# A change to a kernel

A Trainium2 kernel in Tile. Each change is traced through the code before it is run; then its result is given, and at the end why.

## The inputs

From the reference program:

~~~python
D_MODEL = 1024
BATCH = 1
SEQ = 256
DEPTH = 2
EPS = 1e-6
D_FF = -(-8 * D_MODEL // (3 * 256)) * 256
POOL_WINDOWS = (2, 4, 8, 16)
POOL_WIDTH = D_MODEL // 2
POOL_GROUP = POOL_WIDTH // len(POOL_WINDOWS)
HGRN_HEADS = 4
HGRN_DK = 128
HGRN_DV = (D_MODEL // 2) // HGRN_HEADS
HGRN_CHUNK = 64
HGRN_KW = HGRN_HEADS * HGRN_DK
HGRN_VW = HGRN_HEADS * HGRN_DV
HYB_IN = POOL_WIDTH + 2 * HGRN_KW + 2 * HGRN_VW
HYB_OUT = POOL_WIDTH + HGRN_VW
DIL_GROUPS = ((128, 1), (512, 4), (2048, 16))
ATT_HEADS_PER_GROUP = 8
ATT_HEAD_DIM = 64
ATT_GROUP_WIDTH = ATT_HEADS_PER_GROUP * ATT_HEAD_DIM
N_ATT_HEADS = len(DIL_GROUPS) * ATT_HEADS_PER_GROUP
ATT_QKV = 3 * len(DIL_GROUPS) * ATT_GROUP_WIDTH
ATT_OUT = ATT_GROUP_WIDTH
REL_BUCKETS = 32
REL_MAX_DIST = 2048
N_HYB = (DEPTH + 1) // 2
N_ATT = DEPTH // 2
D_MIX = D_MODEL
FOX_HEADS = 8
FOX_HEAD_DIM = 64
FOX_WIDTH = FOX_HEADS * FOX_HEAD_DIM
Q_BLOCK = 128
S5_WIDTH = D_MIX - FOX_WIDTH
S5_GROUP = 16
S5_STATE = 64
def setup_inputs(seed=0):
    out = dict(first_inputs(seed))
    for name, value in second_inputs(seed + 1).items():
        if name != "x":
            out[name + "_2"] = value
    return out
def setup_inputs(seed=0):
    import zlib
    import numpy as np
    out = dict(_drawn_inputs(seed))
    spreads = {}
    factors = {'s5_a_re_2': 64.0,
     's5_a_im_2': 33.464,
     's5_log_dt_2': 41.136,
     's5_b_re_2': 40.496,
     's5_b_im_2': 38.424,
     's5_c_re_2': 51.176,
     's5_c_im_2': 43.112,
     's5_b_glu_2': 52.529,
     'mlstm_conv_b_2': 27.375,
     'mlstm_i_bias_2': 36.987,
     'moe_b_group_2': 22.079,
     'moe_b_expert_2': 26.955}
    for name, (base, spread) in spreads.items():
        noise = np.random.default_rng([zlib.crc32(name.encode()), seed]).standard_normal(out[name].shape)
        drawn = base * np.exp(spread * noise) if base else spread * noise
        out[name] = jnp.asarray(drawn.astype(out[name].dtype))
    for name, factor in factors.items():
        out[name] = (out[name] * factor).astype(out[name].dtype)
    return out
~~~

## The kernel

This version passes the check below. Parts that the changes do not touch are left out, as marked.

~~~python
import math
from contextlib import ExitStack
import numpy as np
import concourse.bass as bass
import concourse.tile as tile
from concourse import mybir
F32 = mybir.dt.float32
F32R = mybir.dt.float32r
BF = mybir.dt.bfloat16
U32 = mybir.dt.uint32
I32 = mybir.dt.int32
AF = mybir.ActivationFunctionType
# ... lines 13 to 23 left out
UNIT = 1024
# ... lines 25 to 73 left out
    P = np.zeros((128, 4, 3, 128), np.float32)
    for g, w in enumerate((2, 4, 8, 16)):
        for s0 in range(2):
# ... lines 77 to 95 left out
def pack(inputs):
    I = {k: _f32(v) for k, v in inputs.items()}
# ... lines 98 to 110 left out
        u.append(form_a(np.concatenate([a, b], axis=2).reshape(1024, 2 * D_FF)))
# ... lines 112 to 168 left out
    cw = I["mlstm_conv_w_2"][0].reshape(4, 2, 8, 128).transpose(3, 2, 1, 0)
# ... lines 170 to 190 left out
class K:
    def __init__(self, tc, a, out, ctx):
        self.tc, self.nc, self.a, self.out = tc, tc.nc, a, out
        nc = self.nc
        E = ctx.enter_context
        self.con = E(tc.tile_pool(name="con", bufs=1))
        self.rawp = E(tc.tile_pool(name="raw", bufs=6))
        self.spl = E(tc.tile_pool(name="spl", bufs=4))
        self.res = E(tc.tile_pool(name="res", bufs=1))
        self.sm = E(tc.tile_pool(name="sm", bufs=2))
        self.tmp = E(tc.tile_pool(name="tmp", bufs=2))
# ... lines 202 to 206 left out
        self.plan = []
        self.ready = []
# ... lines 209 to 212 left out
        self.ident = cm[:, 0:128]
# ... lines 214 to 220 left out
    def later(self):
        st = ExitStack()
# ... lines 223 to 225 left out
    def nm(self, s):
        self.n += 1
        return f"{s}_{self.n}"
    def raw(self, name, i):
        t = self.rawp.tile([128, UNIT], F32, tag="raw", name=self.nm("raw"))
# ... lines 231 to 247 left out
    AHEAD = 2
    def prepare(self):
        nc = self.nc
        name, i = self.plan.pop(0)
        r = self.raw(name, i)
        hi = self.spl.tile([128, UNIT], F32R, tag="whi", name=self.nm("whi"))
        lo = self.spl.tile([128, UNIT], F32R, tag="wlo", name=self.nm("wlo"))
        nc.scalar.copy(hi, r)
        e = nc.gpsimd if (name, i) in self.early else nc.vector
        e.tensor_tensor(lo, r, hi.bitcast(F32), op=ALU.subtract)
        self.ready.append(((name, i), hi, lo))
    def split(self, name, i):
        while self.plan and len(self.ready) <= self.AHEAD:
            self.prepare()
        key, hi, lo = self.ready.pop(0)
# ... lines 263 to 266 left out
    def plan_of(st):
        R = range
        if st == 0:
            return ([("hyb_fq", i) for i in R(8)] + [("hyb_uv", i) for i in R(8)] + [("hyb_g", i) for i in R(4)]
                    + [("hyb_out", i) for i in R(8)])
        if st in (1, 3):
            l = st // 2
            o = [[("ffn_in", l * 44 + 2 * j), ("ffn_in", l * 44 + 2 * j + 1), ("ffn_out", l * 22 + j - 1)] for j in R(22)]
            return o[0][:2] + sum(o[1:], []) + [("ffn_out", l * 22 + 21)]
        if st == 2:
            return [("att_v", i) for i in R(12)] + [("att_qk", i) for i in R(24)] + [("att_out", i) for i in R(4)]
        if st == 4:
            return ([("ev_u", i) for i in R(4)] + [("ev_v", i) for i in R(4)] + [("ev_qk", i) for i in R(8)]
                    + [("ev_out", i) for i in R(4)] + [("s5_glu", i) for i in R(2)]
                    + [("ev_out", i) for i in R(4, 8)])
        if st == 6:
            return ([("od_qk", i) for i in R(16)] + [("od_v", i) for i in R(8)] + [("od_o", i) for i in R(8)]
                    + [("od_out", i) for i in R(8)])
        return []
    def split_act(self, hi, lo, src, eng=None):
        nc = self.nc
        nc.scalar.copy(hi, src)
        (eng or nc.vector).tensor_tensor(lo, src, hi.bitcast(F32), op=ALU.subtract)
    def psw(self, name="pw"):
        return self.pw.tile([128, 512], F32, tag="w", name=self.nm(name))
    def pso(self, name="po"):
        return self.po.tile([128, 512], F32, tag="o", name=self.nm(name))
    def proj_b(self, act, name, u0, nk, ps):
        nc = self.nc
        hi, lo = act
        for kk in range(nk):
            wh, wl = self.split(name, u0 + kk)
            for k2 in range(2):
                k = kk * 2 + k2
                first = (k == 0)
# ... lines 302 to 308 left out
    def proj_a(self, act, name, u, o):
        nc = self.nc
        hi, lo = act
# ... lines 312 to 317 left out
    def proj_a2(self, act, name, u, ps=None):
# ... lines 319 to 328 left out
        wh = self.tmp.tile([128, 256], F32R, tag="swh", name=self.nm("swh"), bufs=1)
# ... lines 330 to 332 left out
    def small_a(self, act, w, nm_):
        nc = self.nc
        hi, lo = act
        wh, wl = w
        ps = self.psw(nm_)
# ... lines 338 to 344 left out
    def act_tiles(self):
        hi = self.res.tile([128, 8, 256], F32R, tag="hTh", name=self.nm("hTh"))
        lo = self.res.tile([128, 8, 256], F32R, tag="hTl", name=self.nm("hTl"))
        return hi, lo
    def feat(self, act, t, src, r, s8):
        nc = self.nc
        hi, lo = act
# ... lines 352 to 355 left out
        for q in range(2):
# ... lines 357 to 368 left out
            ks = slice(q * 4, q * 4 + 4)
# ... lines 370 to 373 left out
    def rsqrt(self, vh):
        V = self.nc.vector
# ... lines 376 to 378 left out
        V.tensor_scalar(t.bitcast(I32), vh.bitcast(I32), 1, None, op0=ALU.logical_shift_right)
# ... lines 380 to 406 left out
    def first_norm(self, i):
        act = self.act_tiles()
        s8, ab, _ = self.mods[i]
        for t in range(2):
            r = self.rms_of(self.halves(self.x[t]))
            u = self.tmp.tile([128, D], F32, tag="big", name=self.nm("xa"), bufs=2)
# ... lines 413 to 415 left out
    def join(self, ps, i, nxt):
        nc = self.nc
        act = self.act_tiles()
        gp = self.mods[i][2]
        us, rs = [], []
        for t in range(2):
            u = self.tmp.tile([128, D], F32, tag="big", name=self.nm("pay"), bufs=2)
# ... lines 423 to 429 left out
        for t in range(2):
# ... lines 431 to 434 left out
            if nxt:
                s8, ab, _ = self.mods[i + 1]
# ... lines 437 to 458 left out
    def modulation(self, i, nbs=range(6)):
# ... lines 460 to 462 left out
        for nb in nbs:
# ... lines 464 to 483 left out
            if nb < 2:
                pt = self.psw("modt")
# ... lines 486 to 492 left out
                    s8 = self.sm.tile([8, 128], F32, tag="s8", name=self.nm("s8"))
# ... lines 494 to 506 left out
    def ffn(self, act, l, hook=None):
        nc = self.nc
        ps = [[self.pso("fo") for n in range(2)] for t in range(2)]
        with self.tc.tile_pool(name=f"ff{l}", bufs=2) as P:
# ... lines 511 to 543 left out
    def out_proj(self, ps, yact, name, ks, nk):
        yh, yl = yact
        for k in ks:
            self.down(ps, (yh[:, k, :], yl[:, k, :]), name, k, k == 0, k == nk - 1)
    def y_tiles(self):
        yh = self.res.tile([128, 8, 256], F32R, tag="yh", name=self.nm("yh"))
        yl = self.res.tile([128, 8, 256], F32R, tag="yl", name=self.nm("yl"))
        return yh, yl
    def hybrid(self, act):
        nc, tc, a = self.nc, self.tc, self.a
        with tc.tile_pool(name="hy", bufs=1) as P:
            yact = self.y_tiles()
            yh, yl = yact
            M = P.tile([128, 9, 128], F32R, name="hM")
            for i0, i1 in ((0, 8), (8, 9)):
                Mr = self.rawp.tile([128, i1 - i0, 128], F32, tag="raw", name=self.nm("raw"))
# ... lines 560 to 590 left out
            for u in range(2):
# ... lines 592 to 602 left out
                for h in range(2):
                    c = slice(h * 256, h * 256 + 256)
                    hd = u * 2 + h
# ... lines 606 to 614 left out
                for t in range(2):
                    pt = self.psw("hlt")
# ... lines 617 to 627 left out
            def levels(t, g, hp):
# ... lines 629 to 631 left out
                for hh in range(2):
                    h = 2 * hp + hh
                    hs = slice(h * 128, (h + 1) * 128)
# ... lines 635 to 695 left out
            for g in range(4):
                gs = slice(g * 128, (g + 1) * 128)
# ... lines 698 to 715 left out
            for t in range(2):
                po = self.psw("ho")
                for h in range(4):
                    hs = slice(h * 128, (h + 1) * 128)
# ... lines 720 to 726 left out
                for h in range(4):
                    hs = slice(h * 128, (h + 1) * 128)
                    nc.scalar.activation(sq[:, hs], po[:, hs], AF.Square, accum_out=ssq[:, t, h:h + 1])
                r = self.rstd_of(ssq[:, t, :], 1.0 / 128, EPS)
                pt = self.psw("hot")
                for h in range(4):
                    hs = slice(h * 128, (h + 1) * 128)
# ... lines 734 to 752 left out
        ps = self.psw("arb")
# ... lines 754 to 758 left out
    def dilated(self, act):
        nc, tc, a = self.nc, self.tc, self.a
        with tc.tile_pool(name="at", bufs=1) as P:
            yact = self.y_tiles()
            yh, yl = yact
# ... lines 764 to 782 left out
            for pr in range(4):
# ... lines 784 to 794 left out
                for hh in range(2):
                    slot = pr * 2 + hh
                    PT = P.tile([128, 2, 3, 256], F32, tag="apt", name=self.nm("apt"), bufs=2)
                    for t in range(2):
# ... lines 799 to 829 left out
                        for s in range(t + 1):
                            pt = self.psw("apt")
# ... lines 832 to 844 left out
    def ln_setup(self, i):
        nc = self.nc
        gr = self.res.tile([128, D], F32, tag="gp", name=self.nm("lngr"), bufs=2)
        br = self.res.tile([128, D], F32, tag="gp", name=self.nm("lnbr"), bufs=2)
        nc.sync.dma_start(out=gr, in_=self.a["ln_g"][i:i + 1, :].to_broadcast([128, D]))
        nc.sync.dma_start(out=br, in_=self.a["ln_b"][i:i + 1, :].to_broadcast([128, D]))
        b8 = self.sm.tile([8, 128], F32, tag="s8", name=self.nm("lnb8"))
        nc.sync.dma_start(out=b8, in_=self.a["ln_b"][i].rearrange("(k n) -> k n", k=8))
        return gr, br, b8
    def ln(self, ps, cols_, last=False):
        nc = self.nc
        gr, br, b8 = cols_
        V = nc.vector
# ... lines 858 to 860 left out
            z = self.tmp.tile([128, D], F32, tag="big", name=self.nm("lnz"), bufs=2)
# ... lines 862 to 886 left out
    def s5_tables(self, P):
# ... lines 888 to 891 left out
        are, aim = pr[:, 0], pr[:, 1]
# ... lines 893 to 926 left out
        v.tensor_tensor(den, are, are, op=ALU.mult)
# ... lines 928 to 940 left out
        for q in range(4):
            js = slice(q * 4, q * 4 + 4)
            E = P.tile([128, 4, 2, 256], F32, tag="s5E", name=self.nm("s5E"), bufs=2)
# ... lines 944 to 967 left out
    def s5_maps(self, P):
# ... lines 969 to 971 left out
        c0 = self.rawp.tile([128, 2, 16, 32], F32, tag="raw", name=self.nm("raw"))
# ... lines 973 to 985 left out
    def even(self, act):
        nc, tc, a = self.nc, self.tc, self.a
        with tc.tile_pool(name="ev", bufs=1) as P:
            yact = self.y_tiles()
            yh, yl = yact
# ... lines 991 to 1012 left out
            def state_space(jj):
                bt = self.rawp.tile([128, 4, 2, 128], F32, tag="raw", name=self.nm("raw"))
# ... lines 1015 to 1017 left out
                    tb = self.rawp.tile([128, 2, 2, 256], F32, tag="raw", name=self.nm("raw"))
# ... lines 1019 to 1021 left out
                for q in range(4):
                    j = jj * 4 + q
                    cb = tabs[q // 2][:, q % 2, 0:1, :].to_broadcast([128, 2, 256])
                    sb = tabs[q // 2][:, q % 2, 1:2, :].to_broadcast([128, 2, 256])
# ... lines 1026 to 1036 left out
                    mg = self.s5m[:, j:j + 1].to_broadcast([128, 256])
                    for i in range(2):
                        nc.vector.tensor_tensor_scan(h[:, i, :], mg, m1[:, i, :], 0.0, ALU.mult, ALU.add)
                    oc = P.tile([128, 2, 256], F32, tag="eoc", name=self.nm("eoc"), bufs=4)
                    os_ = P.tile([128, 2, 256], F32, tag="eos", name=self.nm("eos"), bufs=4)
                    nc.gpsimd.tensor_tensor(oc, h, cb, op=ALU.mult)
                    nc.gpsimd.tensor_tensor(os_, h, sb, op=ALU.mult)
                    outs.append((j, oc, os_))
                py = self.psw("ey")
                terms = ((0, 0, 0), (0, 1, 2), (1, 0, 2), (1, 1, 1))
                for ti, (w, i, ci) in enumerate(terms):
                    for q, (j, oc, os_) in enumerate(outs):
                        nc.tensor.matmul(py[32 * q:32 * q + 32, 0:256], s5c[:, ci, j, :], (oc, os_)[w][:, i, :],
# ... lines 1050 to 1056 left out
            def fox(pr):
# ... lines 1058 to 1064 left out
                for hh in range(2):
                    hd = pr * 2 + hh
                    PT = P.tile([128, 2, 256], F32, tag="ept", name=self.nm("ept"), bufs=2)
                    PTs.append(PT)
                    sel = self.ident[0:8, hd:hd + 1].to_broadcast([8, 128])
                    ps = self.pso("es")
                    pt = self.pso("ept")
                    for t in range(2):
# ... lines 1073 to 1088 left out
                        for s in range(t + 1):
                            nc.tensor.transpose(pt[:, (t + s) * 128:(t + s + 1) * 128], sc[:, s * 128:(s + 1) * 128], self.ident)
                        nc.scalar.copy(PT[:, 0:t + 1, ts], pt[:, t * 128:t * 128 + W].rearrange("p (s t) -> p s t", t=128))
                po = self.pso("eo")
                for hh in range(2):
                    hd = pr * 2 + hh
                    o = po[hh * 64:hh * 64 + 64, 0:256]
                    vs = slice(hd * 64, hd * 64 + 64)
                    nc.tensor.matmul(o, v[:, 0, vs], PTs[hh][:, 0, :], start=True, stop=False)
                    nc.tensor.matmul(o[:, 128:256], v[:, 1, vs], PTs[hh][:, 1, 128:256], start=False, stop=True)
                nc.scalar.copy(yh[:, pr, :], po[:, 0:256])
                nc.vector.tensor_tensor(yl[:, pr, :], po[:, 0:256], yh[:, pr, :].bitcast(F32), op=ALU.subtract)
# ... lines 1101 to 1103 left out
            for t in range(2):
                nc.scalar.copy(v[:, t, :], pv[t])
# ... lines 1106 to 1112 left out
            self.split_act(yh[:, 4:8, :], yl[:, 4:8, :], yg)
            wl = [self.split("s5_glu", kk) for kk in range(2)]
            pgs = [self.psw("eg") for _ in range(2)]
            for n in range(4):
                o = pgs[n // 2][:, (n % 2) * 256:(n % 2) * 256 + 256]
                for k in range(4):
                    wh, wlo = wl[k // 2]
                    c2 = slice(k % 2 * 512 + n * 128, k % 2 * 512 + n * 128 + 128)
                    nc.tensor.matmul(o, wh[:, c2], yh[:, 4 + k, :], start=(k == 0), stop=False)
                    nc.tensor.matmul(o, wh[:, c2], yl[:, 4 + k, :], start=False, stop=False)
                    nc.tensor.matmul(o, wlo[:, c2], yh[:, 4 + k, :], start=False, stop=(k == 3))
            for n in range(4):
# ... lines 1125 to 1128 left out
                self.split_act(yh[:, 4 + n, :], yl[:, 4 + n, :], yg[:, n, :])
            self.out_proj(acc, yact, "ev_out", range(4, 8), 8)
            return acc
    def logsig_tok(self, fT, c0, fb, lf, P, pre):
        nc = self.nc
        n = lf.shape[-1]
        pt = self.psw("lst")
        for t in range(2):
            nc.tensor.transpose(pt[:, t * 32:(t + 1) * 32], fT[:, t * 128:(t + 1) * 128], self.ident[0:32, 0:32])
        z = P.tile([128, 2, n], F32, name=pre + "lsz")
        src = pt[:, 0:64].rearrange("p (t h) -> p t h", t=2)
        nc.vector.tensor_tensor(z, src[:, :, c0:c0 + n], fb[:, None, :].to_broadcast([128, 2, n]), op=ALU.add)
# ... lines 1141 to 1145 left out
        return pt
    def mlstm(self, act):
        nc, tc, a = self.nc, self.tc, self.a
        with tc.tile_pool(name="ml", bufs=1) as P:
            yact = self.y_tiles()
            yh, yl = yact
            pf = self.small_a(act, self.small_w("od_if"), "mf")
            fT = P.tile([32, 256], F32, name="mfT")
            nc.scalar.copy(fT, pf)
            bb = P.tile([128, 16], F32, name="mbb")
            nc.sync.dma_start(out=bb, in_=a["od_bias"][0:1, :].to_broadcast([128, 16]))
            lf = P.tile([128, 2, 8], F32, name="mlf")
            pt = self.logsig_tok(fT, 8, bb[:, 8:16], lf, P, "m")
            li = P.tile([128, 2, 8], F32, name="mli")
            nc.vector.tensor_tensor(li, pt[:, 0:64].rearrange("p (t h) -> p t h", t=2)[:, :, 0:8],
                                    bb[:, None, 0:8].to_broadcast([128, 2, 8]), op=ALU.add)
# ... lines 1162 to 1164 left out
            nc.tensor.matmul(pc[:8, 256:384], li[:, 0, :], self.ident, start=True, stop=True)
            nc.tensor.matmul(pc[:8, 384:512], li[:, 1, :], self.ident, start=True, stop=True)
# ... lines 1167 to 1174 left out
            for i in range(2):
                for t in range(2):
                    nc.tensor.transpose(pm[:, (i * 2 + t) * 8:(i * 2 + t) * 8 + 8], cm[:, i, t * 128:(t + 1) * 128],
                                        self.ident[0:8, 0:8])
# ... lines 1179 to 1185 left out
            for hd in range(8):
                p = self.proj_a2(act, "od_qk", hd * 2, self.pso("mqk"))
                qk = P.tile([128, 2, 256], F32, tag="mqk", name=self.nm("mqk"), bufs=2)
                for i in range(2):
                    z = p[:, i * 256:(i + 1) * 256]
                    nc.scalar.activation(qk[:, i, :], z, AF.Identity, bias=cv[:, hd, i, 4:5], scale=cv[:, hd, i, 3:4])
                    for tap in (2, 1, 0):
                        d = 3 - tap
                        nc.vector.scalar_tensor_tensor(qk[:, i, d:256], z[:, 0:256 - d], cv[:, hd, i, tap:tap + 1],
                                                       qk[:, i, d:256], op0=ALU.mult, op1=ALU.add)
                nc.scalar.activation(qs[:, hd], qk, AF.Silu)
            PT = P.tile([128, 8, 2, 256], F32, name="mPT")
            def scores(hd):
                sel = self.ident[0:8, hd:hd + 1].to_broadcast([8, 128])
                pg = self.psw("mg")
                ps = self.psw("ms")
                pt = self.psw("mpt")
                for t in range(2):
# ... lines 1204 to 1209 left out
                    nc.scalar.activation(dm, dm, AF.Exp, bias=ncm[:, t, hd:hd + 1])
                    nc.tensor.matmul(ps[:, cs], qs[:, hd, 0, ts], qs[:, hd, 1, 0:W], start=True, stop=True)
# ... lines 1212 to 1216 left out
                    nc.vector.tensor_tensor(dn, dn, emt[:, t, hd:hd + 1], op=ALU.max)
# ... lines 1218 to 1220 left out
                    for s in range(t + 1):
                        nc.tensor.transpose(pt[:, (t + s) * 128:(t + s + 1) * 128], dm[:, s * 128:(s + 1) * 128], self.ident)
                    nc.scalar.copy(PT[:, hd, 0:t + 1, ts], pt[:, cs].rearrange("p (s t) -> p s t", t=128))
            v = P.tile([128, 2, 1024], F32, name="mv")
            for n in range(2):
# ... lines 1226 to 1229 left out
                for t in range(2):
                    nc.scalar.copy(v[:, t, n * 512:(n + 1) * 512], pv[t])
            for u in range(4):
# ... lines 1233 to 1236 left out
                for hh in range(2):
                    hd = 2 * u + hh
                    vs = slice(hd * 128, hd * 128 + 128)
                    o = po[:, hh * 256:hh * 256 + 256]
                    nc.tensor.matmul(o, v[:, 0, vs], PT[:, hd, 0, :], start=True, stop=False)
                    nc.tensor.matmul(o[:, 128:256], v[:, 1, vs], PT[:, hd, 1, 128:256], start=False, stop=True)
                y = P.tile([128, 2, 256], F32, tag="myo", name=self.nm("myo"), bufs=2)
                nc.vector.tensor_tensor(y, po.rearrange("p (c t) -> p c t", c=2), so, op=ALU.mult)
                self.split_act(yh[:, 2 * u:2 * u + 2, :], yl[:, 2 * u:2 * u + 2, :], y)
# ... lines 1246 to 1248 left out
    def gating(self, act, gw, gb, P):
# ... lines 1250 to 1253 left out
        nc.scalar.copy(gT, pg)
        pt = self.psw("gt")
        for t in range(2):
            nc.tensor.transpose(pt[:, t * 32:(t + 1) * 32], gT[:, t * 128:(t + 1) * 128], self.ident[0:32, 0:32])
        lg = P.tile([128, 2, 20], F32, name="glg")
        v.tensor_tensor(lg, pt[:, 0:64].rearrange("p (t h) -> p t h", t=2)[:, :, 0:20],
                        gb[:, None, :].to_broadcast([128, 2, 20]), op=ALU.add)
        k = [0]
        def T(shape):
            k[0] += 1
            return P.tile(shape, F32, name=f"gs{k[0]}")
        def first_of(eq):
            c = T([128, 2, 4])
# ... lines 1267 to 1269 left out
            o = T([128, 2, 4])
            v.scalar_tensor_tensor(o, c, 1.0, eq, op0=ALU.is_equal, op1=ALU.mult)
# ... lines 1272 to 1274 left out
        m = T([128, 2, 1])
        v.tensor_reduce(m, g, axis=AX.X, op=ALU.max)
        d = T(B4)
        v.tensor_tensor(d, g, m.to_broadcast(B4), op=ALU.subtract)
        eq = T(B4)
        v.tensor_scalar(eq, d, 0.0, None, op0=ALU.is_equal)
        ohg = first_of(eq)
        e = T(B4)
        nc.scalar.activation(e, d, AF.Exp)
        s = T([128, 2, 1])
        v.tensor_reduce(s, e, axis=AX.X, op=ALU.add)
        gval = T([128, 2, 1])
        v.reciprocal(gval, s)
        pr = T([128, 2, 4, 4])
        ea = lg[:, :, 4:20].rearrange("p t (g j) -> p t g j", g=4)
        for t in range(2):
            v.tensor_tensor(pr[:, t], ea[:, t], ohg[:, t, :, None].to_broadcast([128, 4, 4]), op=ALU.mult)
        sel = T(B4)
        for t in range(2):
            v.tensor_reduce(sel[:, t, :], pr[:, t].rearrange("p g j -> p j g"), axis=AX.X, op=ALU.add)
        m2 = T([128, 2, 1])
        v.tensor_reduce(m2, sel, axis=AX.X, op=ALU.max)
        v.tensor_tensor(sel, sel, m2.to_broadcast(B4), op=ALU.subtract)
        ex = T(B4)
        nc.scalar.activation(ex, sel, AF.Exp)
        sx = T([128, 2, 1])
        v.tensor_reduce(sx, ex, axis=AX.X, op=ALU.add)
        v.reciprocal(sx, sx)
        v.tensor_tensor(ex, ex, sx.to_broadcast(B4), op=ALU.mult)
        v1 = T([128, 2, 1])
        v.tensor_reduce(v1, ex, axis=AX.X, op=ALU.max)
        eq1 = T(B4)
        v.tensor_tensor(eq1, ex, v1.to_broadcast(B4), op=ALU.is_equal)
        oh1 = first_of(eq1)
        ex2 = T(B4)
        v.scalar_tensor_tensor(ex2, oh1, -2.0, ex, op0=ALU.mult, op1=ALU.add)
        v2 = T([128, 2, 1])
        v.tensor_reduce(v2, ex2, axis=AX.X, op=ALU.max)
        eq2 = T(B4)
        v.tensor_tensor(eq2, ex2, v2.to_broadcast(B4), op=ALU.is_equal)
        oh2 = first_of(eq2)
        sv = T([128, 2, 1])
        v.tensor_tensor(sv, v1, v2, op=ALU.add)
        v.reciprocal(sv, sv)
        v.tensor_tensor(sv, sv, gval, op=ALU.mult)
        oh12 = T(B4)
        v.tensor_tensor(oh12, oh1, oh2, op=ALU.add)
        mask = P.tile([128, 2, 4, 4], BF, name="gmask")
        for t in range(2):
            v.tensor_tensor(mask[:, t], ohg[:, t, :, None].to_broadcast([128, 4, 4]),
                            oh12[:, t, None, :].to_broadcast([128, 4, 4]), op=ALU.mult)
        v.tensor_tensor(oh1, oh1, v1.to_broadcast(B4), op=ALU.mult)
        v.tensor_tensor(oh2, oh2, v2.to_broadcast(B4), op=ALU.mult)
        v.tensor_tensor(oh1, oh1, oh2, op=ALU.add)
        v.tensor_tensor(oh1, oh1, sv.to_broadcast(B4), op=ALU.mult)
        comb = T([128, 2, 4, 4])
        for t in range(2):
            v.tensor_tensor(comb[:, t], ohg[:, t, :, None].to_broadcast([128, 4, 4]),
# ... lines 1333 to 1339 stand in the diff
        acc = self.acc_tiles()
        with tc.tile_pool(name=f"moe{l}", bufs=1) as P:
            order = []
# ... lines 1343 to 1363 stand in the diff
                k, t = fifo.pop(0)
                assert k == (e, i), (k, e, i)
                return t
            y0, y1 = self.y_tiles()
            xh = y0.rearrange("p k t -> p (k t)").rearrange("p (t d) -> p t d", t=2)
            xl = y1.rearrange("p k t -> p (k t)").rearrange("p (t d) -> p t d", t=2)
            for t in range(2):
                nc.scalar.copy(xh[:, t, :], self.x[t])
                V.tensor_tensor(xl[:, t, :], self.x[t], xh[:, t, :].bitcast(F32), op=ALU.subtract)
            io = P.tile([128, 64], F32, name="io")
            nc.sync.dma_start(out=io, in_=a["c_iota"])
            gw = self.small_w("moe_gw", l)
            gb = P.tile([128, 20], F32, name="ggb")
            nc.sync.dma_start(out=gb, in_=a["moe_gb"][l:l + 1, :].to_broadcast([128, 20]))
            fetch(len(ring))
            tri = P.tile([128, 256], BF, name="tri")
            nc.gpsimd.tensor_copy(tri, self.triu)
            one = P.tile([128, 128], BF, name="oneb")
            nc.gpsimd.memset(one, 1.0)
            comb, mask = self.gating(act, gw, gb, P)
            pr = self.psw("rk")
            nc.tensor.matmul(pr[:, 0:16], tri[:, 0:128], mask[:, 0, :], start=True, stop=True)
            nc.tensor.matmul(pr[:, 16:32], tri[:, 128:256], mask[:, 0, :], start=True, stop=False)
            nc.tensor.matmul(pr[:, 16:32], tri[:, 0:128], mask[:, 1, :], start=False, stop=True)
            for t in range(2):
# ... lines 1389 to 1404 stand in the diff
                V.scalar_tensor_tensor(rem, pr[:, 32:48], c, rem, op0=ALU.is_gt, op1=ALU.add)
            totf = P.tile([128, 1], F32, name="totf")
            V.tensor_reduce(totf, rem, axis=AX.X, op=ALU.add)
# ... lines 1408 to 1432 stand in the diff
                cw = P.tile([128, 1], F32, tag="cw", name=self.nm("cw"), bufs=3)
                oT = P.tile([128, 256], F32R, tag="oT", name=self.nm("oT"), bufs=2)
                V.tensor_scalar(oT, pt[:, 0:256], 0.0, None, op0=ALU.not_equal)
# ... lines 1436 to 1455 stand in the diff
                    V.scalar_tensor_tensor(yl[:, c], y[n], cw, yh[:, c].bitcast(F32), op0=ALU.mult, op1=ALU.subtract)
                return yh, yl
            def scatter(oT, ys, first, last):
                yh, yl = ys
                for t in range(2):
                    for n in range(2):
                        c = slice(n * 512, n * 512 + 512)
# ... lines 1463 to 1502 stand in the diff
                    return P.tile(shape, dt, tag=f"v{k[0]}", name=self.nm("v"))
                has = T([128, 16])
                V.tensor_scalar(has, rem, 0.0, None, op0=ALU.is_gt)
                cs = T([128, 16])
                V.tensor_tensor_scan(cs, self.ones[:, 0:16], has, 0.0, ALU.mult, ALU.add)
                sel = T([128, 16])
                V.scalar_tensor_tensor(sel, cs, 1.0, has, op0=ALU.is_equal, op1=ALU.mult)
# ... lines 1510 to 1522 stand in the diff
                V.scalar_tensor_tensor(sc, sel, 1.0, rem, op0=ALU.mult, op1=ALU.mult, accum_out=r1)
                pb = T([128, 2])
                cb = T([128, 2])
                for t in range(2):
                    V.scalar_tensor_tensor(sc, sel, 1.0, pos[:, t, :], op0=ALU.mult, op1=ALU.mult,
                                           accum_out=pb[:, t:t + 1])
                    V.scalar_tensor_tensor(sc, sel, 1.0, comb[:, t, :], op0=ALU.mult, op1=ALU.mult,
                                           accum_out=cb[:, t:t + 1])
                V.scalar_tensor_tensor(pb, r1.to_broadcast([128, 2]), -64.0, pb, op0=ALU.mult, op1=ALU.add)
                V.tensor_tensor(rem, rem, sel, op=ALU.subtract)
                oh = T([128, 2, 2, 64], F32R)
                oc = T([128, 2, 2, 64])
                for t in range(2):
                    V.tensor_tensor(oh[:, t], io[:, None, :].to_broadcast([128, 2, 64]),
                                    pb[:, t:t + 1, None].to_broadcast([128, 2, 64]), op=ALU.is_equal)
                    V.tensor_scalar(oc[:, t], oh[:, t].bitcast(F32), cb[:, t:t + 1], None, op0=ALU.mult)
                xg = T([128, 1024])
                for n in range(2):
                    ps = self.psw("xg")
                    c = slice(n * 512, n * 512 + 512)
                    for t in range(2):
                        o = oh[:, t].rearrange("p h s -> p (h s)")
                        nc.tensor.matmul(ps, o, xh[:, t, c], start=(t == 0), stop=False)
# ... lines 1546 to 1558 stand in the diff
                        k_ = i * 2 + k2
                        for h in range(2):
# ... lines 1561 to 1577 stand in the diff
        return acc
    def run(self, lo=0, hi=8):
        nc, tc = self.nc, self.tc
        act = None
        self.plan = [u for st in range(lo, min(hi, 5)) for u in self.plan_of(st)]
        self.early = {u for st in range(lo + 1, 7) for u in self.plan_of(st)[:3]}
        if lo == 6:
            self.plan = self.plan_of(6)
        self.hi = hi
        def hook(P):
            self.s5_tables(P)
            self.att_bias(P)
        if lo < 4:
            self.mod_setup()
            for _ in self.modulation(lo, (0, 1, 2, 3)):
                pass
            self.bg.append(self.modulation(lo, (4, 5)))
        if 1 < lo < 5:
            with tc.tile_pool(name="s5t", bufs=2) as P:
                hook(P)
        for st in range(lo, hi):
            if st < 4:
                if st == lo and st < 3 and st + 1 < hi:
                    self.bg.append(self.modulation(st + 1))
                self.every = self.EVERY[st]
                if act is None:
                    act = self.first_norm(st)
                if st == 0:
                    ps = self.hybrid(act)
                elif st == 2:
                    ps = self.dilated(act)
                else:
                    ps = self.ffn(act, st // 2, hook if st == 1 else None)
                self.drain()
                if st < 2 and st + 2 < hi:
                    self.bg.append(self.modulation(st + 2))
                act = self.join(ps, st, st < 3 and st + 1 < hi)
# ... lines 1615 to 1627 stand in the diff
                nc.sync.dma_start(out=self.out[t * 128:(t + 1) * 128, :], in_=self.x[t])
    def raw_feat(self):
        nc = self.nc
        act = self.act_tiles()
        for t in range(2):
            self.feat(act, t, self.x[t], None, None)
        return act
def build(tc, aps, out, lo=0, hi=8):
    with ExitStack() as ctx:
        k = K(tc, aps, out, ctx)
        k.dram = ctx.enter_context(tc.tile_pool(name="dr", bufs=1, space=DRAM))
        k.run(lo, hi)
def kernel(**inputs):
    import concourse.bacc as bacc
# ... lines 1642 to 1644 left out
    aps = {n: nc.dram_tensor(f"in_{n}", v.shape, mybir.dt.from_np(v.dtype), kind="ExternalInput").ap()
           for n, v in arrays.items()}
    out = nc.dram_tensor("out_0", (S, D), F32, kind="ExternalOutput").ap()
# ... lines 1648 to 1651 left out
~~~

## The check

Each version is built for the chip and then run in the instruction-level simulator with its race detector on. The run must end, and the outputs must be finite and agree with the reference within bounds. A version can fail by a data race, a semaphore race, a deadlock, NaN or inf, wrong values, a read of memory that it has not written, or a refusal by the build. The simulator fills memory that was never written with NaN and refuses most reads of bytes that still belong to an earlier tile. Tile gives a tile its slot at its first write; tiles of one tag take their slots in the order in which the code first writes them, while other ready work may be reordered; a deadlock over slots is found when the kernel is built.

## Change 1, to the kernel above

~~~diff
--- before.py
+++ after.py
@@ -1333,7 +1333,13 @@
                             oh1[:, t, None, :].to_broadcast([128, 4, 4]), op=ALU.mult)
         return comb.rearrange("p t g j -> p t (g j)"), mask.rearrange("p t g j -> p t (g j)")
     CAP = 64
-    MW = 4
+    MW = 8
+    def gate_up(self, G, xT, s0, w, i, c0, c1):
+        for k2 in range(2):
+            k = i * 2 + k2
+            for h in range(2):
+                self.nc.tensor.matmul(G[64 * h:64 * h + 64, :], xT[:, k, s0 + 64 * h:s0 + 64 * h + 64],
+                                      w[h][:, k2 * 512 + c0:k2 * 512 + c1], start=(k == 0), stop=(k == 7))
     def moe(self, act, l):
         nc, tc, a = self.nc, self.tc, self.a
         V = nc.vector
@@ -1343,21 +1349,24 @@
             for p in range(8):
                 for i in (0, 1, 2, 3, 4, 5):
                     order += [(2 * p, i), (2 * p + 1, i)]
-            ring = ["whi", "raw", "wlo", "raw", "mw"] * 4 + ["raw"] * 6
-            ring = ["whi", "wlo", "raw"] * 4 + ["raw"] * 2 + ["mw"] * self.MW
-            pools = {"whi": self.spl, "wlo": self.spl, "raw": self.rawp, "mw": P}
+            ring = ["ab"] + ["mw"] * self.MW + ["whi", "wlo", "raw"] * 4 + ["raw", "big", "gp"] * 2
+            pools = {"whi": self.spl, "wlo": self.spl, "raw": self.rawp, "mw": P, "ab": self.res, "gp": self.res,
+                     "big": self.tmp}
+            bufs = {"mw": self.MW, "gp": 2}
             fifo = []
             nf = [0]
             def tile_of(kind):
-                kw = {"bufs": self.MW} if kind == "mw" else {}
+                kw = {"bufs": bufs[kind]} if kind in bufs else {}
                 return pools[kind].tile([128, UNIT], F32, tag=kind, name=self.nm("mw"), **kw)
+            def place():
+                nf[0] += 1
+                return tile_of(ring[(nf[0] - 1) % len(ring)])
             def fetch(n=1):
                 for _ in range(n):
                     if not order:
                         return
                     e, i = order.pop(0)
-                    t = tile_of(ring[nf[0] % len(ring)])
-                    nf[0] += 1
+                    t = place()
                     nc.sync.dma_start(out=t, in_=a["moe_w"][l * 16 + e, i])
                     fifo.append(((e, i), t))
             def get(e, i):
@@ -1389,16 +1398,6 @@
                 nc.tensor.matmul(pr[:, 32:48], one, mask[:, t, :], start=(t == 0), stop=(t == 1))
             pos = P.tile([128, 2, 16], F32, name="pos")
             V.tensor_tensor(pos, pr[:, 0:32].rearrange("p (t e) -> p t e", t=2), mask, op=ALU.mult)
-            OH = P.tile([128, 2, 1024], F32R, name="OH")
-            OC = P.tile([128, 2, 1024], F32, name="OC")
-            for g in range(4):
-                gs = slice(g * 256, g * 256 + 256)
-                for t in range(2):
-                    o = OH[:, t, gs].rearrange("p (e s) -> p e s", e=4)
-                    V.tensor_tensor(o, io[:, None, :].to_broadcast([128, 4, 64]),
-                                    pos[:, t, g * 4:g * 4 + 4, None].to_broadcast([128, 4, 64]), op=ALU.is_equal)
-                    nc.gpsimd.tensor_tensor(OC[:, t, gs].rearrange("p (e s) -> p e s", e=4), o.bitcast(F32),
-                                            comb[:, t, g * 4:g * 4 + 4, None].to_broadcast([128, 4, 64]), op=ALU.mult)
             rem = P.tile([128, 16], F32, name="rem")
             V.tensor_scalar(rem, pr[:, 32:48], 64.0, None, op0=ALU.is_gt)
             for c in (128.0, 192.0):
@@ -1408,25 +1407,32 @@
             tot = P.tile([128, 1], I32, name="tot")
             V.tensor_copy(tot, totf)
             def gather(g):
+                OH = P.tile([128, 2, 256], F32R, tag="OH", name=self.nm("OH"), bufs=2)
+                OC = P.tile([128, 2, 256], F32, tag="OC", name=self.nm("OC"), bufs=2)
+                for t in range(2):
+                    o = OH[:, t, :].rearrange("p (e s) -> p e s", e=4)
+                    V.tensor_tensor(o, io[:, None, :].to_broadcast([128, 4, 64]),
+                                    pos[:, t, g * 4:g * 4 + 4, None].to_broadcast([128, 4, 64]), op=ALU.is_equal)
+                    nc.gpsimd.tensor_tensor(OC[:, t, :].rearrange("p (e s) -> p e s", e=4), o.bitcast(F32),
+                                            comb[:, t, g * 4:g * 4 + 4, None].to_broadcast([128, 4, 64]), op=ALU.mult)
                 tag = ("hTh", "hTl")[g % 2]
                 xT = self.res.tile([128, 8, 256], F32, tag=tag, name=self.nm("xT"))
-                gs = slice(g * 256, g * 256 + 256)
                 for q in range(4):
                     ps = self.psw("xg")
                     for kk in range(2):
                         ks = slice((q * 2 + kk) * 128, (q * 2 + kk) * 128 + 128)
                         o = ps[:, kk * 256:kk * 256 + 256]
                         for t in range(2):
-                            nc.tensor.matmul(o, xh[:, t, ks], OH[:, t, gs], start=(t == 0), stop=False)
-                            nc.tensor.matmul(o, xl[:, t, ks], OH[:, t, gs], start=False, stop=(t == 1))
+                            nc.tensor.matmul(o, xh[:, t, ks], OH[:, t, :], start=(t == 0), stop=False)
+                            nc.tensor.matmul(o, xl[:, t, ks], OH[:, t, :], start=False, stop=(t == 1))
                     evac(xT[:, q * 2:q * 2 + 2, :], ps.rearrange("p (k t) -> p k t", k=2), q)
-                return xT
+                return xT, OC
             def evac(dst, v, q):
                 if q % 2:
                     V.tensor_copy(dst, v)
                 else:
                     nc.scalar.copy(dst, v)
-            def back(oc, S_):
+            def back(oc):
                 pt = self.psw("oT")
                 for t in range(2):
                     nc.tensor.transpose(pt[:, t * 128:(t + 1) * 128], oc[t], self.ident)
@@ -1436,20 +1442,18 @@
                 V.tensor_reduce(cw, pt[:, 0:256], axis=AX.X, op=ALU.add)
                 return oT, cw
             def hidden(G):
-                n = G.shape[1]
-                s = P.tile([128, 2, 128], F32, tag="hs", name=self.nm("hs"), bufs=2)
-                nc.scalar.activation(s[:, 0:n, :], G[:, :, 0, :], AF.Silu)
-                h = P.tile([128, 2, 128], F32, tag="hd", name=self.nm("hd"), bufs=2)
-                V.tensor_tensor(h[:, 0:n, :], s[:, 0:n, :], G[:, :, 1, :], op=ALU.mult)
+                s = P.tile([128, 128], F32, tag="hs", name=self.nm("hs"), bufs=2)
+                nc.scalar.activation(s, G[:, 0, :], AF.Silu)
+                h = P.tile([128, 128], F32, tag="hd", name=self.nm("hd"), bufs=2)
+                V.tensor_tensor(h, s, G[:, 1, :], op=ALU.mult)
                 pt = self.psw("hT")
-                for f in range(n):
-                    nc.tensor.transpose(pt[:, f * 128:(f + 1) * 128], h[:, f, :], self.ident)
-                hT = P.tile([128, 2, 128], F32, tag="hT", name=self.nm("hT"), bufs=2)
-                nc.scalar.copy(hT[:, 0:n, :], pt[:, 0:n * 128].rearrange("p (f s) -> p f s", f=n))
+                nc.tensor.transpose(pt[:, 0:128], h, self.ident)
+                hT = P.tile([128, 128], F32, tag="hT", name=self.nm("hT"), bufs=2)
+                nc.scalar.copy(hT, pt[:, 0:128])
                 return hT
             def scaled(y, cw):
-                yh = P.tile([128, 1024], F32R, tag="yh", name=self.nm("yh"), bufs=2)
-                yl = P.tile([128, 1024], F32R, tag="yl", name=self.nm("yl"), bufs=2)
+                yh = P.tile([128, 1024], F32R, tag="yh", name=self.nm("yh"), bufs=1)
+                yl = P.tile([128, 1024], F32R, tag="yl", name=self.nm("yl"), bufs=1)
                 for n in range(2):
                     c = slice(n * 512, n * 512 + 512)
                     nc.scalar.activation(yh[:, c], y[n], AF.Copy, scale=cw)
@@ -1463,40 +1467,7 @@
                         ts = slice(t * 128, t * 128 + 128)
                         nc.tensor.matmul(acc[t][n], oT[:, ts], yh[:, c], start=first, stop=False, skip_group_check=True)
                         nc.tensor.matmul(acc[t][n], oT[:, ts], yl[:, c], start=False, stop=last, skip_group_check=True)
-            xT = gather(0)
-            late = None
-            for p in range(8):
-                G = self.psw("mg")
-                for i in range(4):
-                    w = [get(2 * p + h, i) for h in range(2)]
-                    for k2 in range(2):
-                        k = i * 2 + k2
-                        for h in range(2):
-                            s0 = (p % 2) * 128 + 64 * h
-                            nc.tensor.matmul(G[64 * h:64 * h + 64, :], xT[:, k, s0:s0 + 64],
-                                             w[h][:, k2 * 512:(k2 + 1) * 512], start=(k == 0), stop=(k == 7))
-                    fetch(2)
-                if late is not None:
-                    scatter(*late)
-                oT, cw = back([OC[:, t, p * 128:(p + 1) * 128] for t in range(2)], 128)
-                hT = hidden(G.rearrange("p (f h c) -> p f h c", f=2, h=2))
-                if p % 2 == 1 and p < 7:
-                    xT = gather(p // 2 + 1)
-                y = [self.psw("my") for n in range(2)]
-                for f in range(2):
-                    w = [get(2 * p + h, 4 + f) for h in range(2)]
-                    for n in range(2):
-                        for h in range(2):
-                            nc.tensor.matmul(y[n][64 * h:64 * h + 64, :], hT[:, f, 64 * h:64 * h + 64],
-                                             w[h][:, n * 512:(n + 1) * 512], start=(f == 0), stop=(f == 1))
-                    fetch(2)
-                late = (oT, scaled(y, cw), p == 0, p == 7)
-            scatter(*late)
-            if l == 0 and self.hi > 6:
-                self.plan = self.plan_of(6)
-                while len(self.ready) <= self.AHEAD:
-                    self.prepare()
-            def block(b):
+            def front(b):
                 k = [0]
                 def T(shape, dt=F32):
                     k[0] += 1
@@ -1510,13 +1481,13 @@
                 sc = T([128, 16])
                 ef = T([128, 1])
                 V.scalar_tensor_tensor(sc, sel, 1.0, io[:, 0:16], op0=ALU.mult, op1=ALU.mult, accum_out=ef)
-                V.tensor_scalar(ef, ef, float(l * 16 - 1), None, op0=ALU.add)
+                V.tensor_scalar(ef, ef, float(l * 16 - 1), float(l * 16), op0=ALU.add, op1=ALU.max)
                 ei = T([128, 1], I32)
                 V.tensor_copy(ei, ef)
                 e = nc.values_load(ei[0:1, 0:1], engines=[mybir.EngineType.SP], min_val=l * 16, max_val=l * 16 + 15)
                 w = []
                 for i in range(6):
-                    t = tile_of("raw")
+                    t = place() if b == 0 else tile_of("raw")
                     nc.sync.dma_start(out=t, in_=a["moe_w"][bass.ds(e, 1), i].rearrange("o p n -> (o p) n"))
                     w.append(t)
                 r1 = T([128, 1])
@@ -1546,13 +1517,14 @@
                         nc.tensor.matmul(ps, o, xl[:, t, c], start=False, stop=(t == 1))
                     nc.scalar.copy(xg[:, c], ps)
                 xb = T([128, 8, 128])
-                for q in range(4):
+                for q in range(2):
                     ps = self.psw("xt")
-                    for kk in range(2):
-                        k_ = q * 2 + kk
+                    for kk in range(4):
+                        k_ = q * 4 + kk
                         nc.tensor.transpose(ps[:, kk * 128:kk * 128 + 128], xg[:, k_ * 128:(k_ + 1) * 128], self.ident)
-                    evac(xb[:, q * 2:q * 2 + 2, :], ps[:, 0:256].rearrange("p (k t) -> p k t", k=2), q)
-                oT, cw = back([oc[:, t].rearrange("p h s -> p (h s)") for t in range(2)], 128)
+                    evac(xb[:, q * 4:q * 4 + 4, :], ps.rearrange("p (k t) -> p k t", k=4), q)
+                return w, xb, back([oc[:, t].rearrange("p h s -> p (h s)") for t in range(2)])
+            def rest(w, xb, oT, cw):
                 G = self.psw("mg")
                 for i in range(4):
                     for k2 in range(2):
@@ -1561,17 +1533,64 @@
                             c0 = k2 * 512 + h * 256
                             nc.tensor.matmul(G[64 * h:64 * h + 64, 0:256], xb[:, k_, 64 * h:64 * h + 64],
                                              w[i][:, c0:c0 + 256], start=(k_ == 0), stop=(k_ == 7))
-                hT = hidden(G[:, 0:256].rearrange("p (f h c) -> p f h c", f=1, h=2))
+                hT = hidden(G[:, 0:256].rearrange("p (h c) -> p h c", h=2))
                 y = [self.psw("my") for n in range(2)]
                 for n in range(2):
                     for h in range(2):
-                        nc.tensor.matmul(y[n][64 * h:64 * h + 64, :], hT[:, 0, 64 * h:64 * h + 64],
+                        nc.tensor.matmul(y[n][64 * h:64 * h + 64, :], hT[:, 64 * h:64 * h + 64],
                                          w[4 + h][:, n * 512:(n + 1) * 512], start=True, stop=True)
                 scatter(oT, scaled(y, cw), False, True)
+            xT, OC = gather(0)
+            late = None
+            for p in range(8):
+                s0 = (p % 2) * 128
+                parts = ((0, 512),) if p < 7 else ((0, 256), (256, 512))
+                ws = None
+                Gs = []
+                for c0, c1 in parts:
+                    G = self.psw("mg")[:, 0:c1 - c0]
+                    if ws is None:
+                        ws = []
+                        for i in range(4):
+                            ws.append([get(2 * p + h, i) for h in range(2)])
+                            if p == 7:
+                                continue
+                            self.gate_up(G, xT, s0, ws[i], i, c0, c1)
+                            fetch(2)
+                    if p == 7:
+                        for i in range(4):
+                            self.gate_up(G, xT, s0, ws[i], i, c0, c1)
+                    Gs.append(G)
+                if late is not None:
+                    scatter(*late)
+                oT, cw = back([OC[:, t, s0:s0 + 128] for t in range(2)])
+                hT = []
+                for G in Gs:
+                    v = G.rearrange("p (f h c) -> p f h c", h=2, c=128)
+                    hT += [hidden(v[:, f]) for f in range(v.shape[1])]
+                if p % 2 == 1 and p < 7:
+                    xT, OC = gather(p // 2 + 1)
+                y = [self.psw("my") for n in range(2)]
+                for f in range(2):
+                    w = [get(2 * p + h, 4 + f) for h in range(2)]
+                    for n in range(2):
+                        for h in range(2):
+                            nc.tensor.matmul(y[n][64 * h:64 * h + 64, :], hT[f][:, 64 * h:64 * h + 64],
+                                             w[h][:, n * 512:(n + 1) * 512], start=(f == 0), stop=(f == 1))
+                    fetch(2)
+                late = (oT, scaled(y, cw), p == 0, p == 7)
+                if p == 6:
+                    first = front(0)
+            scatter(*late)
+            if l == 0 and self.hi > 6:
+                self.plan = self.plan_of(6)
+                while len(self.ready) <= self.AHEAD:
+                    self.prepare()
             n = nc.values_load(tot[0:1, 0:1], min_val=0, max_val=7)
             def more(b):
                 with tc.If(n > b):
-                    block(b)
+                    w, xb, (oT, cw) = first if b == 0 else front(b)
+                    rest(w, xb, oT, cw)
                     if b < 6:
                         more(b + 1)
             more(0)
@@ -1615,13 +1634,12 @@
             else:
                 if act is None:
                     act = self.raw_feat()
-                c = self.ln_setup(st - 4)
-                if st == 4:
-                    ps = self.even(act)
-                elif st == 6:
-                    ps = self.mlstm(act)
+                if st % 2:
+                    ps = self.moe(act, (st - 5) // 2)
+                    c = self.ln_setup(st - 4)
                 else:
-                    ps = self.moe(act, (st - 5) // 2)
+                    c = self.ln_setup(st - 4)
+                    ps = self.even(act) if st == 4 else self.mlstm(act)
                 act = self.ln(ps, c, last=(st == 7))
         if hi < 8:
             for t in range(2):
~~~

### Trace

1. The hunks in order.
 - `MW` goes 4 to 8, and `gate_up` issues the gate/up matmuls for columns c0:c1.
 - The ring becomes `["ab"] + ["mw"]*8 + ["whi","wlo","raw"]*4 + ["raw","big","gp"]*2`. `place()` takes the next ring position, and `gp` and `mw` get explicit bufs.
 - The whole-width `OH`/`OC` build goes. `gather` makes per-group `OH`/`OC` [128,2,256] with bufs=2 and returns `xT, OC`.
 - `back` loses an argument. `hidden` handles one 128-column f. `scaled` drops to bufs=1.
 - The old main loop is removed. `block` splits into `front` (selection, index, weight loads, xg/xb, back) and `rest` (matmuls, scatter).
 - The clamp gains `max` with l*16, and `xb` is evacuated in two halves.
 - The new main loop splits G in two at p=7 and calls `front(0)` after p=6. `more(b)` uses `first` when b is 0.
 - In `run`, `ln_setup` moves behind `moe`.

2. Ring against pools. Length is 1+8+12+6 = 27: ab 1, mw 8, whi 4, wlo 4, raw 4+2 = 6, big 2, gp 2. The pools give `spl` bufs=4, `rawp` bufs=6, `tmp` bufs=2, and gp bufs=2, so each tag is filled exactly. The other makers of `ab` are left out. Does gp collide with gr/br of `ln_setup`? Those tiles would be live across `moe` in the old order. `ps = self.moe(...)` now precedes `c = self.ln_setup(st - 4)`, which closes it.

3. Fetch counts. `order` holds 8·6·2 = 96 entries and `fetch(len(ring))` takes 27. The first pair (tiles 0 and 1) is used, then `fetch(2)` loads 27 and 28 into their places. In a middle trip, pair 20 uses 40 and 41, then loads 67 and 68. After pair 34, 27+68 = 95 are loaded and one remains, so that `fetch(2)` takes it and returns at `if not order`. This is p=5, i=4. At p=7 the `continue` skips `fetch`, but nothing is left to load. `get` pops (14,0),(15,0)... in order, so the assert holds. The fetches leave `nf[0]` at 96.

4. Main loop arithmetic. For p<7, G is 512 wide and the view gives f=2; at p=7 each G is 256 wide and f=1. Columns 0:256 are f=0 with both h, as the old view `p (f h c)` had them. `gate_up` uses `s0 + 64*h`, with s0 0 or 128 into the 256-wide xT, as before. `OC[:, t, s0:s0+128]` matches the old p*128 slice inside group p//2, since `back` runs before the next `gather` rebinds `OC`. Two `hT` tiles are live with bufs=2, which suffices.

5. Reduced buffers. Does `yh` with bufs=1 block? `scaled` for p is written after `scatter(*late)` of p-1, its last reader, so it closes. `oT` has bufs=2. After p=6 the late oT and the one of `front(0)` are live; at p=7 `scatter(*late)` frees the first before `back` asks again. `cw` has 3. This closes too.

6. Space. mw adds 16 KiB per partition. OH/OC go from 16 to 8 KiB, hs/hd/hT from 6 to 3, and yh/yl from 16 to 8. The net of the printed tiles is 3 KiB less, so no sum is needed.

7. Clamp. With no overflow `sel` is all zero, ef = 0, and ef + l*16-1 lies under `min_val=l*16`. `front(0)` now runs unconditionally, but `op1=ALU.max` lifts it to l*16. That closes the out-of-bounds question. `first` simply goes unused when n is 0.

8. Which slots does `front(0)` take? `place() if b == 0` uses positions 96..101 mod 27 = 15..20. Position 9 starts whi, wlo, raw, so 15..20 are whi, wlo, raw, whi, wlo, raw. The tiles still unread are 84..95, at positions 3..14: six mw, two whi, two wlo, two raw. So whi is 2+2 = 4 of 4, wlo 4 of 4, raw 4 of 6. The loads themselves find slots, and the p=7 loop frees the first set.

9. How long are those six tiles held? Their readers are the matmuls `w[i][:, c0:c0 + 256]` and `w[4 + h][...]` in `rest`. `rest` is called only inside `with tc.If(n > b)`. Between `front(0)` and that If stand, among others, the p=7 trip, `scatter(*late)` and, for l=0 with `self.hi > 6`, `while len(self.ready) <= self.AHEAD: self.prepare()`.

10. Run those prepares. The plan for stages 0 to 4 has been consumed by stage 4, so `ready` is empty. AHEAD = 2 gives three passes (lengths 0, 1, 2), each making one raw, one whi and one wlo that stay in `ready` until `mlstm` splits them. Before the change nothing else held whi or wlo here, and 3 of 4 fitted. Now whi has 2 held by `first`, leaving 2: pass one takes one, pass two takes the other, and pass three's `nc.scalar.copy(hi, r)` has no slot. wlo is the same: 2 + 3 = 5 against 4.

11. Could a slot free itself? The first two prepared pairs are last read in `mlstm`, after `moe`. The other two whi tiles are read by `rest` inside the If. So the third copy must come after the If, although the code writes it before. Could the scheduler simply move it behind the If? Then its raw tile must be followed. The raw tag is first written in code order, so r3 takes its slot before the raws of `front(1)`, and r3 is released only after the third copy and its subtract.

12. Inside the nested If, `front(1)` loads `t = tile_of("raw")` six times and needs all 6 raw slots before its `rest`. One is held by r3, whose reader waits for a whi slot last read by `rest(first)` within the same outer If. Instructions outside an If cannot be interleaved with those inside it, so the copy cannot run between `rest(first)` and `front(1)`. The sixth raw has no slot either. Keeping the copy before the If stalls on whi, and moving it after stalls on raw; both ways are circular.

13. Does the branch apply? `build` has hi=8 and `run` sets `self.hi = hi`; stage 5 calls `moe(act, 0)`, so l=0 and 8 > 6. The lines of `kernel` that call `build` are left out, but the defaults cover stages 0 to 7.

14. Remaining places. `xb` in two halves fills 4·128 = 512 columns, one bank, and `evac` covers k 0..3 and 4..7. `front(1)` reuses the v tags only after `rest` has read `xb`. `rem` is updated in `front(0)`, while `tot` was computed earlier, so the trip count stays.

15. Weighing. Arithmetic, indices and the clamp hold. The fault is slot exhaustion: two whi and two wlo slots are held from `front(0)` across three prepares that need three of each, with their last reads only inside the later If. It depends on no data and no timing. The forecast is a cycle over slots, found when the kernel is built.

Verdict before the run: it deadlocks (chance of passing: 4 in 100).

### Result

The version deadlocked.

~~~text
DeadlockException: Deadlock detected!
Tile swh_2669_13471 (needed by I-13473, InstTensorCopy from kernel.py::288) is waiting for a slot of tag 'swh' of pool 'tmp' (bufs=1); all of that tag's slots are held by swh_2393_11879.
Tile whi_2139_10929 (needed by I-10931, InstTensorCopy from kernel.py::255) is waiting for a slot of tag 'whi' of pool 'spl' (bufs=4); all of that tag's slots are held by mw_2095_10765, mw_2098_10771, whi_2133_10917, whi_2136_10923.
Tile mw_2156_11016 (needed by I-10947, BassTileConditionalBlock from kernel.py::1591) is waiting for a slot of tag 'raw' of pool 'raw' (bufs=6); only 3 of that tag's slots are held (by mw_2097_10769, mw_2100_10775, raw_2138_10927), but this control-flow block can't start until as many are free as its body uses.
Tile lngr_2387_11866 (needed by I-11868, InstDMACopy from kernel.py::849) is waiting for a slot of tag 'gp' of pool 'res' (bufs=2); all of that tag's slots are held by lnbr_2361_11769, lngr_2360_11768.
Tile mw_2709_13703 (needed by I-13704, InstDMACopy from kernel.py::1370) is waiting for a slot of tag 'ab' of pool 'res' (bufs=1); all of that tag's slots are held by mw_2671_13477.
Tile lnb8_3174_15428 (needed by I-15429, InstDMACopy from kernel.py::852) is waiting for a slot of tag 's8' of pool 'sm' (bufs=2); all of that tag's slots are held by lnb8_2362_11772, lnb8_2389_11870.
If the tiles on a line above must be live at the same time, raise bufs= for their tag or give some of them another tag.
  line 1666, in kernel: with tile.TileContext(nc) as tc:
~~~

## Trying a fix

Steps 8 to 12 found it: `mw_2095` and `mw_2098` are the two `whi` tiles of `first`, `whi_2139` the third prepare's. `mw_2097` and `mw_2100` also keep two of the six `raw` slots that the If needs. `rest(*first)` must therefore precede both prepares and If, retaining the early `front(0)`.

~~~diff
--- before.py
+++ after.py
@@ -1583,4 +1583,6 @@
                     first = front(0)
             scatter(*late)
+            w, xb, (oT, cw) = first
+            rest(w, xb, oT, cw)
             if l == 0 and self.hi > 6:
                 self.plan = self.plan_of(6)
@@ -1590,9 +1592,9 @@
             def more(b):
                 with tc.If(n > b):
-                    w, xb, (oT, cw) = first if b == 0 else front(b)
+                    w, xb, (oT, cw) = front(b)
                     rest(w, xb, oT, cw)
                     if b < 6:
                         more(b + 1)
-            more(0)
+            more(1)
         return acc
     def run(self, lo=0, hi=8):
~~~

All weights, `xb`, `oT` and `cw` of `first` are now released before the prepares and no longer cross into the If, whose remaining fronts have all six `raw` slots. No tile is added. With `tot` zero, `sel`, `cb`, `oT` and `cw` are zero, so the unconditional block adds zero to the sums, given finite weights. Remaining risk is a second fault behind the deadlock, such as the count of `psw` slots, whose pool is left out. A pass is likely. Chance of passing: 84 in 100.

The patched version passed the check.

The pass confirms that the deadlock is gone; it proves neither hunk alone, and the patched version was not run on a chip. The patch cures the fault and gives up skipping the first block's `rest` when nothing overflows.

"must therefore precede both prepares and If" is too strong. Other ready work may be reordered, so a call after the prepares but before the If could also do, as could giving all that `first` holds tags that neither the prepares nor the body use. The first was not run.

## Why change 1 failed

The deciding rule is in the message: a control-flow block "can't start until as many are free as its body uses". A tile written before an If and read inside it keeps its slot until that If ends, so the two raw tiles of `first` leave only four of the six for the nested If and close a cycle even without the prepares (not run). Before the change, `block(b)` loaded and read its weights inside the same If.

On a chip. The build stops while the instructions are being ordered, so no program exists and nothing reaches a chip.

The trace in hindsight. The forecast was right and the cause was reached by steps 8 to 10.

Step 12 puts the raw shortage at the nested loads, "The sixth raw has no slot either"; the outer block already waits at entry. Step 15 blames the whi and wlo slots "held from `front(0)` across three prepares", but the raw tiles held across the entry are a cycle of their own.

Step 14 closes on "only after `rest` has read `xb`", an order inside the body; the `xb` of `first`, written before the If, keeps its slot until that If ends. Step 5 closes `oT` and `cw` by the same kind of order, though `first` holds one of each across the entry while `front(1)` writes those tags in the body. In the patched version none of them crosses the entry; whether any of these tags blocked was not run.

To carry over. When a change moves tile writes ahead of a Tile `If` whose body still reads them, count, per tag, the slots held across the entry against all those the body uses, and include any tile written in between, both as one that holds a slot and as one that needs one.
